# A change to a kernel

A Trainium2 kernel in raw Bass. Each change is traced through the code before it is run; then its result is given, and at the end why.

## The inputs

From the reference program:

~~~python
D_MODEL = 1024
BATCH = 1
SEQ = 512
DEPTH = 1
DEC_BATCH = 8
DEC_SEQ = 4
PAST_LEN = 4096
PAGE_SIZE = 128
N_BRANCH = 4
BRANCH_W = D_MODEL // N_BRANCH
GDN_H = 4
GDN_DK = 64
GDN_DV = BRANCH_W // GDN_H
HG_H = 4
HG_DK = 64
HG_DV = BRANCH_W // HG_H
SSD_H = 8
SSD_P = BRANCH_W // SSD_H
SSD_N = 64
SSD_G = 2
ML_H = 4
ML_DK = 64
ML_DV = BRANCH_W // ML_H
CONV_K = 4
CHUNK = 64
D_FF = -(-8 * D_MODEL // (3 * 256)) * 256
EPS = 1e-6
NEG = -1e30
GDN_CONV_W = 2 * GDN_H * GDN_DK + GDN_H * GDN_DV
SSD_CONV_W = SSD_H * SSD_P + 2 * SSD_G * SSD_N
IN_SPLITS = (GDN_CONV_W, GDN_H * GDN_DV, GDN_H, GDN_H,
             HG_H * HG_DK, HG_H * HG_DK, HG_H * HG_DV, HG_H * HG_DV,
             SSD_H * SSD_P, SSD_CONV_W, SSD_H,
             ML_H * ML_DK, ML_H * ML_DK, ML_H * ML_DV, ML_H * ML_DV, ML_H, ML_H,
             N_BRANCH * D_MODEL)
kernel_name = 'hybrid_gdn_hgrn2_ssd_mlstm_step'
~~~

The reference program's inputs, by name, type and shape:

~~~text
x_prompt: float32 [1, 512, 1024]
x_sample: float32 [8, 4, 1024]
c_prompt: float32 [1, 1024]
c_sample: float32 [8, 1024]
state_gdn: float32 [1, 8, 4, 64, 64]
state_gdn_conv: float32 [1, 8, 3, 768]
state_hgrn: float32 [1, 8, 4, 64, 64]
state_ssd: float32 [1, 8, 8, 64, 32]
state_ssd_conv: float32 [1, 8, 3, 512]
state_mlstm_c: float32 [1, 8, 4, 64, 64]
state_mlstm_n: float32 [1, 8, 4, 64]
state_mlstm_m: float32 [1, 8, 4]
ada_w: float32 [1, 1024, 6144]
ada_b: float32 [1, 6144]
norm1_w: float32 [1, 1024]
norm2_w: float32 [1, 1024]
w_in: float32 [1, 1024, 7960]
gdn_conv_w: float32 [1, 4, 768]
gdn_conv_b: float32 [1, 768]
gdn_a_log: float32 [1, 4]
gdn_dt_bias: float32 [1, 4]
gdn_norm_w: float32 [1, 64]
hg_lb_logits: float32 [1, 256]
hg_norm_w: float32 [1, 64]
ssd_conv_w: float32 [1, 4, 512]
ssd_conv_b: float32 [1, 512]
ssd_a_log: float32 [1, 8]
ssd_dt_bias: float32 [1, 8]
ssd_d: float32 [1, 8]
ssd_norm_w: float32 [1, 256]
ml_b_i: float32 [1, 4]
ml_b_f: float32 [1, 4]
ml_norm_w: float32 [1, 64]
w_branch: float32 [1, 4, 256, 1024]
w_out: float32 [1, 1024, 1024]
ffn_w_in: float32 [1, 1024, 5632]
ffn_w_out: float32 [1, 2816, 1024]
final_norm_w: float32 [1024]
~~~

## The kernel

This version passes the check below. Parts that the changes do not touch are left out, as marked.

~~~python
from contextlib import ExitStack
import numpy as np
import concourse.bass as bass
from concourse import mybir
F32 = mybir.dt.float32
F32R = mybir.dt.float32r
U32 = mybir.dt.uint32
ALU = mybir.AluOpType
ACT = mybir.ActivationFunctionType
AX = mybir.AxisListType
P = 128
D = 1024
KD = D // P
T = 512
B0, C0, SCR = 5120, 8704, 11264
NB, ND = 8, 4
NS = NB * ND
TA = T + NS
HN = TA // 2
# ... lines 20 to 27 left out
MIX_ORDER = [0, 1, 2, 9, 10, 4, 5, 6, 11, 12, 13]
EARLY = 2 * len(MIX_ORDER)
MIX_ORDER += [8, 14]
Z_ORDER = [3, 7]
GROUP_COLS = [0, 256, 512, 768, 1032, 1288, 1544, 1800, 2056, 2312, 2568, 2832, 3088, 3344, 3600]
C_GB, C_GA, C_DT, C_MI, C_MF, C_GATE = 1024, 1028, 2824, 3856, 3860, 3864
GQ, GK, GV, GZ, HQ, HF, HI, HG, SZ, SX, SB, SC, MQ, MK, MV, MO = 0, 2, 4, 6, 8, 10, 12, 14, 16, 18, 20, 21, 22, 24, 26, 28
# ... lines 35 to 47 left out
M_FFA = M_WOUT + KD
# ... lines 49 to 51 left out
V_ADAB, V_N1, V_N2, V_NF, V_GCW, V_GCB, V_SCW, V_SCB, V_1 = 0, 48, 56, 64, 72, 96, 102, 118, 122
V_SN, V_GN, V_HN, V_MN, V_2 = 122, 124, 125, 126, 127
# ... lines 54 to 74 left out
class Chain:
    def __init__(self, sem, stages):
        self.sem, self.stages = sem, stages
        self.at = {(t, name): n for n, (t, name, _) in enumerate(stages)}
    def begin(self, eng, t, name):
        n = self.at[(t, name)]
        if n:
            eng.wait_ge(self.sem, n)
    def after(self, eng, t, name):
        eng.wait_ge(self.sem, self.at[(t, name)] + 1)
# ... lines 85 to 149 left out
def blocks_of(t):
    return [slice(0, DK), slice(DK, P)] if t < NT else [slice(0, NS)]
SEQUENCE = []
# ... lines 153 to 155 left out
SEQUENCE += [("mix", _n) for _n in range(EARLY, 2 * len(MIX_ORDER))]
# ... lines 157 to 167 left out
TILE_DONE = [RESULT[(u, 3)] + 1 for u, (kind, v) in enumerate(SEQUENCE) if kind == "mix"]
READ_OF = {g: (u, part) for (u, part), g in RESULT.items()}
def units_through(f):
    return TILE_DONE[2 * MIX_ORDER.index(f // 2) + f % 2]
# ... lines 172 to 201 left out
def cost(name, engine, t=0):
# ... lines 203 to 208 left out
def shared_order(chains):
    free = {"pe": 0.0, "dve": 0.0, "act": 0.0}
    at = {c: 0 for c in chains}
    when = {}
    ready = {c: 0.0 for c in chains}
    out, unit, part_, evac = [], 0, 0, []
# ... lines 215 to 221 stand in the diff
        for c in chains:
            if at[c] >= len(chains[c]):
                continue
            t, name, eng = chains[c][at[c]]
            needs = [when.get(("x", n[1]) if n[0] == "x" else n) for n in NEEDS.get((c, t, name), [])]
            if None in needs:
# ... lines 228 to 231 left out
                best, best_rank = (start, c, t, name, eng), rank
        if evac:
            start = max(free["act"], evac[0][0])
            if best is None or start <= best[0]:
                best = (start, "x", evac[0][1], "read", "act")
        late, freed = when.get(("s", NT, "s_statec")), when.get(("x", ADA_READ[6]))
# ... lines 238 to 244 stand in the diff
                if best is None or start <= best[0]:
                    best = (start, "x", split, ("lo" if side else "hi") + str(e), eng)
        if unit < UNITS:
            kind, v = SEQUENCE[unit]
            bank = part_ % 2 if kind == "mix" else 0 if kind == "ada" else 1
            needs = [("x", BANK_FREE[(unit, bank)])] if BANK_FREE[(unit, bank)] else []
            if kind == "turn":
                needs.append(("x", ADA_READ[v]))
            if kind == "mix":
                needs.append(("lo", v, part_ // 2))
            behind = kind == "mix" and v >= EARLY
            filler = unit >= EARLY
            known = all(n in when for n in needs) and not (behind and late is None)
            start = max([free["pe"]] + [when.get(n, 0.0) for n in needs] + ([late + 4.0] if behind and late else []))
# ... lines 259 to 268 left out
        if c == "x" and name == "read":
            free[eng] = start + 0.5
            when[("x", t + 1)] = free[eng]
            evac.pop(0)
        elif c == "x" and eng != "pe":
            free[eng] = start + 0.7
            when[(name[:2], split, stage_ // 2)] = free[eng] + 0.1
            stage_ += 1
            if stage_ == 4:
                split, stage_ = split + 1, 0
        elif c == "x":
            kind, v = SEQUENCE[t]
            free[eng] = start + {"mix": 1.55, "ada": 0.9, "turn": 0.9}[kind]
            if kind == "mix" and part_ % 2:
                when[("half", v, part_ // 2)] = free[eng] + 0.1
# ... lines 284 to 288 left out
        else:
            free[eng] = start + cost(name, eng, t)
            ready[c] = free[eng] + 0.1
            when[(c, t, name)] = ready[c]
# ... lines 293 to 298 left out
def trunk(nc, A, O):
    ctx = ExitStack()
    with ctx:
        ctx.enter_context(nc.allow_non_contiguous_dma(reason="state vectors, a few KB"))
        def sb(name, shape):
            return ctx.enter_context(nc.sbuf_tensor(name, shape, F32))
        def sem(name):
            return ctx.enter_context(nc.semaphore(name))
        ps = ctx.enter_context(nc.psum_tensor("ps", [P, 8, 512], F32))
        cst = sb("cst", [P, K_N])
        vt = sb("vt", [P, V_2])
        mod = sb("mod", [P, 6 * KD, NB + 1])
        coef = sb("coef", [P, KD, NB + 1])
# ... lines 312 to 337 left out
        guards = [nc.sbuf_tensor(name, shape, F32) for name, shape in twice]
        ring, hT, pj, scr, _ = (g.__enter__() for g in guards)
        for g in reversed(guards):
            g.__exit__(None, None, None)
        ring_parts, hT_parts, pj_parts, scr_parts, h_hi = (ctx.enter_context(nc.sbuf_tensor(name + "_parts", shape, F32R)) for name, shape in twice)
# ... lines 343 to 345 left out
        ada_rows = part(4744, 2048)
# ... lines 347 to 351 left out
        wx_hi = ctx.enter_context(nc.sbuf_tensor("wx_hi", [P, 2, 512], F32R))
        vrow = part(4488, 2 * P).rearrange("p (a c) -> p a c", a=2)
# ... lines 354 to 368 left out
        S_h1, S_h2, S_h3 = (part(C0 + 2048 + P * n, P).rearrange("k (p v) -> k p v", p=2) for n in range(3))
        hKdV_s = part(C0 + 2048, 512)
        hKd, hV = hKdV_s[:, 0:256], hKdV_s[:, 256:512]
        h_Ue = part(C0, 2048)
        hrow2 = part(C0 + 1600, 512)
        h_lo = hT_parts[:, :, :]
        w_hi, w_lo = ([scr_parts[:, B0 + (2 * e + q) * PIECE:B0 + (2 * e + q + 1) * PIECE] for e in range(2)] for q in range(2))
# ... lines 376 to 383 stand in the diff
        f_lo = [pj_parts[:, 8 + i, :] for i in range(KF)]
        wb_slot = [kg[:, :, :].rearrange("p a n -> p (a n)")[:, 0:KD * P].rearrange("p (n c) -> p n c", c=P),
                   pj[:, 22:24, :].rearrange("p a n -> p (a n)")[:, 0:KD * P].rearrange("p (n c) -> p n c", c=P)]
        rms = [[Er[:, :], Vr[:, :]]] + [[pj[:, f, :], pj[:, f + 1, :]] for f in (0, 2, 8)]
        gates = [pj[:, f, :] for f in GBUF] + [Er[:, :], Vr[:, :]]
        def piece(m):
# ... lines 390 to 407 left out
        sum_groups = cst[:, K_SUM:K_SUM + NB + 1]
# ... lines 409 to 414 left out
        d_cst, d_vec, d_x, d_c, d_wsm, d_row, d_hist, d_st = (sem(n) for n in
            ("d_cst", "d_vec", "d_x", "d_c", "d_wsm", "d_row", "d_hist", "d_st"))
        d_q = {n: sem(f"d_q_{n}") for n in ("gdn", "hgrn", "ssd", "mlstm")}
        d_wb = [sem("d_wb0"), sem("d_wb1")]
        d_xout, d_xin = sem("d_xout"), sem("d_xin")
        d_tail_g, d_tail_s = sem("d_tail_g"), sem("d_tail_s")
        w_split_hi, w_split = sem("w_split_hi"), sem("w_split")
        w_done = sem("w_done")
        gate_read = sem("gate_read")
# ... lines 424 to 430 stand in the diff
        rms_ready, branch_ready = sem("rms_ready"), sem("branch_ready")
        merged = sem("merged")
        squared, summed = sem("squared"), sem("summed")
        y_ready, y_done, y_act, y_dve = (sem(n) for n in ("y_ready", "y_done", "y_act", "y_dve"))
        w_in_slot = [sem(f"w_in_slot{n}") for n in range(R)]
        w_used = sem("w_used")
        zeroed, c_clear = sem("zeroed"), sem("c_clear")
        x_done, x_read = sem("x_done"), sem("x_read")
        tile_read = sem("tile_read")
        lin_done, lin_read = sem("lin_done"), sem("lin_read")
        stored = sem("stored")
        pre_s, gdn_s, hgrn_s, rest_s, mid_s = sem("pre"), sem("gdn"), sem("hgrn"), sem("rest"), sem("mid")
# ... lines 443 to 446 left out
        pre = Chain(pre_s, [(0, n, e) for n, e in pre])
# ... lines 448 to 458 left out
        phases = [("ada1", 8), ("window", len(MIX_ORDER) + 16), ("z", len(Z_ORDER)), ("gate", 16), ("wout", 4), ("ffa", 22), ("ffb", 16)]
# ... lines 460 to 484 left out
        def _(sp):
# ... lines 486 to 492 left out
            def load(kind, slot, idx):
                full = ring[:, slot, :]
                if kind in ("ada1", "ada2", "mixer", "z", "wout"):
                    src = kp({"ada1": "ada_w", "ada2": "ada_w", "mixer": "w_in", "z": "w_in", "wout": "w_out"}[kind])
                    if kind in ("mixer", "z"):
                        c0 = GROUP_COLS[(MIX_ORDER if kind == "mixer" else Z_ORDER)[idx]]
                    else:
                        c0 = idx * 256 + (2048 if kind == "ada2" else 0)
                    dst = full.rearrange("p (k c) -> p k c", k=KD)
                    for h in range(2):
                        sp.dma_start(dst[:, 4 * h:4 * h + 4, :], src[:, 4 * h:4 * h + 4, bass.ds(c0, 256)]).then_inc(w_in_slot[slot], 16)
                elif kind == "gate":
                    dst = full.rearrange("p (k e c) -> p k e c", k=KD, e=2)
                    for e in range(2):
                        c0 = C_GATE + (2 * (idx % 2) + e) * D + idx // 2 * P
                        sp.dma_start(dst[:, :, e, :], kp("w_in")[:, :, c0:c0 + P]).then_inc(w_in_slot[slot], 16)
                elif kind == "ffa":
# ... lines 510 to 517 left out
            def vectors():
                rows = lambda a, n: A[a].rearrange("o (r c) -> (o r) c", c=P)
                for name, at, n in (("ada_b", V_ADAB, 48), ("norm1_w", V_N1, 8), ("norm2_w", V_N2, 8),
                                    ("gdn_conv_b", V_GCB, 6), ("ssd_conv_b", V_SCB, 4)):
                    sp.dma_start(vrow[at:at + n, 0, :], rows(name, n)).then_inc(d_vec, 16)
                sp.dma_start(vrow[V_NF:V_NF + 8, 0, :], A["final_norm_w"].rearrange("(r c) -> r c", c=P)).then_inc(d_vec, 16)
                sp.dma_start(vrow[V_GCW:V_GCW + 24, 0, :], A["gdn_conv_w"].rearrange("o k (r c) -> (o k r) c", c=P)).then_inc(d_vec, 16)
                sp.dma_start(vrow[V_SCW:V_SCW + 16, 0, :], A["ssd_conv_w"].rearrange("o k (r c) -> (o k r) c", c=P)).then_inc(d_vec, 16)
                sp.dma_start(vrow[0:2, 1, :], rows("ssd_norm_w", 2)).then_inc(d_vec, 16)
                for n, name in enumerate(("gdn_norm_w", "hg_norm_w", "ml_norm_w")):
                    for h in range(2):
                        sp.dma_start(vrow[2 + n:3 + n, 1, h * DK:(h + 1) * DK], A[name]).then_inc(d_vec, 16)
                sp.dma_start(hrow[0:1, 256:264], A["ssd_d"]).then_inc(d_vec, 16)
                sp.dma_start(hrow[0:1, 0:256], A["hg_lb_logits"]).then_inc(d_vec, 16)
# ... lines 532 to 540 left out
            for at, c0, w in ((R_G, C_GA, 4), (R_S, C_DT, 8), (R_M, C_MF, 4), (R_B, C_GB, 4), (R_I, C_MI, 4)):
                sp.dma_start(wsm[:, :, at:at + w], kp("w_in")[:, :, c0:c0 + w]).then_inc(d_wsm, 16)
# ... lines 543 to 548 left out
            for n in range(8, len(loads)):
# ... lines 550 to 553 left out
                else:
                    sp.wait_ge(x_done, last_unit[(held, hidx)] + 1)
# ... lines 556 to 601 left out
            for idx in range(counts["gate"]):
                if idx < 2:
                    sp.wait_ge(x_done, TILE_DONE[EARLY + 2 * idx + 1])
# ... lines 605 to 618 left out
                if idx in (5, 6):
                    p = idx - 5
                    for q in range(2):
                        store(O[16][0, :, 2 * p + q].rearrange("b k -> k b"), Q_n[q * DK:(q + 1) * DK, p, :])
                        store(O[8][0, 0, 2 * p + q].unsqueeze(1), S_n[q * DK:(q + 1) * DK, p, 0:1])
                if idx == 7:
                    store(O[9][0].rearrange("o h -> h o"), MTr[R_M:R_M + 4, T - 1:T])
                    store(O[17][0].rearrange("b h -> h b"), MTr[R_M:R_M + 4, T + ND - 1:TA:ND])
# ... lines 627 to 662 left out
        def _(pool):
# ... lines 664 to 672 left out
            for chain, name, tl, po, so, d in ((gdn, "g_tailc", g_tail, O[3], O[11], d_tail_g), (rest, "s_tailc", s_tail, O[6], O[14], d_tail_s)):
                chain.after(pool, PRE, name)
                pool.dma_start(po[0, 0], tl[NS - 3:NS, :]).then_inc(d, 16)
                for b in range(NB):
                    r0 = NS + ND * b + 1
                    pool.dma_start(so[0, b], tl[r0:r0 + 3, :]).then_inc(d, 16)
        @block.tensor
        def _(pe):
            def mm(out, lhsT, rhs, start=True, stop=True):
                return pe.matmul(out, lhsT, rhs, start=start, stop=stop, skip_group_check=True)
            def tr(out, in_):
                n = in_.shape[0]
                return pe.transpose(out, in_, ident[0:n, 0:n])
            pe.wait_ge(d_cst, 16)
            pre.begin(pe, 0, "ct")
            for k in range(KD):
                last = tr(ps[:, 5, (NB + 1) * k:(NB + 1) * (k + 1)], ctok(pj)[0:NB + 1, k * P:(k + 1) * P])
            last.then_inc(pre_s, 1)
            def ada_rows_of(out, slot):
                for k in range(KD):
# ... lines 693 to 698 stand in the diff
                pre.begin(pe, 0, f"x{d}")
                for a in range(NT):
                    tr(ps[:, 0, a * P:(a + 1) * P], xtok(pj)[:, a, d * P:(d + 1) * P])
                tr(ps[:, 1, 0:NS], xstok(pj)[:, d * P:(d + 1) * P]).then_inc(pre_s, 1)
                landed(pe, d % R, d)
                ada_rows_of(ps[:, (2, 3, 6, 7)[d // 2], d % 2 * 256:d % 2 * 256 + 256], d % R).then_inc(w_used, 1)
                pre.begin(pe, 0, f"ss{d}")
# ... lines 706 to 718 stand in the diff
                    last = mm(ps[:, 4 + h, 0:HN], ones, pair_buf[d % 2][:, h * HN:(h + 1) * HN], d == 0, d == KD - 1)
                last.then_inc(summed, 1)
            def three(out, wh, wl, hi, lo, start, stop):
                mm(out, wh, hi, start, False)
                mm(out, wl, hi, False, False)
                return mm(out, wh, lo, False, stop)
            def unit_part(u, part_):
                kind, v = SEQUENCE[u]
                bank = part_ % 2 if kind == "mix" else 0 if kind == "ada" else 1
                if (part_ < 2 if kind == "mix" else part_ == 0) and BANK_FREE[(u, bank)]:
                    pe.wait_ge(x_read, BANK_FREE[(u, bank)])
                if kind == "mix":
# ... lines 731 to 737 stand in the diff
                        c = slice(h * HN, (h + 1) * HN)
                        last = three(ps[:, bank, 0:HN], wh[:, k % 4, :], wl[:, k % 4, :], h_hi[:, k, c], h_lo[:, k, c], k == 0, k == KD - 1)
                    if part_ == 1:
                        last.then_inc(x_half, 1)
                elif kind == "ada":
                    n = load_of[("ada2", 2 * v + part_)]
                    landed(pe, n % R, n)
                    last = ada_rows_of(ps[:, bank, part_ * 256:(part_ + 1) * 256], n % R)
                else:
                    pe.wait_ge(x_read, ADA_READ[v])
                    for c in range(4):
                        last = mm(ps[:, bank, c * 9:(c + 1) * 9], rstd[:, c * P:(c + 1) * P], sum_groups)
                if (u, part_) in RESULT:
                    last.then_inc(x_done, 1)
            def pick(h, n):
                return ident[0:NR, h:h + 1].to_broadcast([NR, n])
# ... lines 754 to 757 left out
            def half(q):
                return slice(q * DK, (q + 1) * DK)
            def block(t, j, b):
                return slice((t + j) * P + b * DK, (t + j) * P + (b + 1) * DK)
            def tails(feats, hist, bank):
                for n in range(len(feats)):
                    tr(ps[:, bank + 1, 256 + n * 24:256 + (n + 1) * 24], hist[0:3 * NB, n * P:(n + 1) * P])
                for n, f in enumerate(feats):
                    last = tr(ps[0:2 * NS, bank + n // 4, (n % 4) * P:(n % 4 + 1) * P], pj[:, f, T - NS:TA])
                return last
            def q_products(bank, col, Qt, qs):
                for p in range(2):
                    for b in range(NB):
                        for q in range(2):
                            at = col + p * NS + ND * b
                            last = mm(ps[half(q), bank + q, at:at + ND], Qt[half(q), p, b, :], qs[half(q), p, ND * b:ND * b + ND],
                                      False, p == 1 and b == NB - 1)
                return last
            def gdn_samples_pe():
                B0_, B1_ = ps[:, 4, :], ps[:, 5, :]
                t, w, l = NT, NS, NS
                c = slice(T, TA)
# ... lines 780 to 784 left out
                for p in range(2):
                    tr(B0_[0:w, p * P:(p + 1) * P], pj[:, GK + p, c])
                    tr(B0_[0:w, 256 + p * P:256 + (p + 1) * P], pj[:, GV + p, c])
# ... lines 788 to 845 left out
                for p in range(2):
                    last = tr(B0_[0:w, p * P:(p + 1) * P], g_sk[:, p * w:(p + 1) * w])
# ... lines 848 to 1126 left out
            def rest_pe():
# ... lines 1128 to 1135 left out
                for n in range(3):
                    rest.begin(pe, PRE, f"s_rcol{n}")
                    for t in range(2 * n, min(2 * n + 2, NT + 1)):
                        c0, w = t * P, (P if t < NT else NS)
# ... lines 1140 to 1222 left out
                for t in range(NT + 1):
# ... lines 1224 to 1257 left out
                    else:
# ... lines 1259 to 1263 left out
                        outputs(t, 2, on, v(bD), S_n, Q_n[:, :, :].unsqueeze(3).to_broadcast([P, 2, NB, DK]), f(bQ), 256).then_inc(rest_s, 1)
# ... lines 1265 to 1281 left out
            for chain, t, name, engine in order:
                if engine == "pe" and chain == "x":
                    unit_part(t, int(name[-1]))
                elif engine == "pe":
                    next(gens[chain])
            def product(m, bank, hi, lo, start=True, stop=True, at=None, tiles_split=None, tiles=act_split):
                pe.wait_ge(w_split, (m if at is None else at) + 1)
                wh, wl = parts(m)
                n = len(hi)
                for k in range(n):
                    if tiles_split is not None:
                        pe.wait_ge(tiles, tiles_split + k + 1)
                    for h in range(2):
                        c = slice(h * HN, (h + 1) * HN)
                        o = ps[:, bank + h, 0:HN]
                        mm(o, wh[:, k, :], hi[k][:, c], start and k == 0, False)
                        mm(o, wl[:, k, :], hi[k][:, c], False, False)
                        last = mm(o, wh[:, k, :], lo[k][:, c], False, stop and k == n - 1)
                last.then_inc(w_done, 1)
            h_parts = [h_hi[:, k, :] for k in range(KD)], [h_lo[:, k, :] for k in range(KD)]
            for k in range(M_WOUT + LAG):
# ... lines 1303 to 1306 left out
                if 2 <= k < 6:
                    n = k - 2
                    mid.begin(pe, 0, f"o_ss{n}")
                    for f in range(2):
                        for h in range(2):
                            last = mm(ps[:, 4 + 2 * f + h, 0:HN], ones if n == 2 else b64, rms[n][f][:, h * HN:(h + 1) * HN])
                    last.then_inc(mid_s, 1)
                if k >= M_GATE + LAG:
# ... lines 1315 to 1322 left out
                    for h in range(2):
                        for kk in range(2):
                            last = mm(ps[:, 4 + 2 * (j % 2) + h, 0:HN], wb_slot[d % 2][:, 2 * n + kk, :],
                                      pj[:, BR[2 * n + kk], h * HN:(h + 1) * HN], kk == 0, kk == 1)
# ... lines 1327 to 1348 left out
            for k in range(KD):
                pe.wait_ge(act_split, KD + 2 + k)
                for e in range(2):
                    wh, wl = parts(M_FFA + e)
                    for h in range(2):
                        c = slice(h * HN, (h + 1) * HN)
                        last = three(ps[:, 4 * e + h, 0:HN], wh[:, k, :], wl[:, k, :], h_hi[:, k, c], h_lo[:, k, c], k == 0, k == KD - 1)
# ... lines 1356 to 1362 left out
            def ffb(d, par, kind):
                if kind == "later":
                    pe.wait_ge(tile_read, d + (tiles_before["ffb"] - 1))
                for e in range(2):
                    c = slice(11 * e, 11 * e + 11)
# ... lines 1368 to 1377 left out
            def turn(t, bank, k0=0):
                w = P if t < NT else NS
                for k in range(k0, KD):
                    if t == 0:
                        pe.wait_ge(y_ready, k + 1)
                    last = tr(ps[0:w, bank + k // 4, (k % 4) * P:(k % 4 + 1) * P], xT[:, k, t * P:t * P + w])
# ... lines 1384 to 1396 left out
                pe.wait_ge(y_act, t - 2)
                pe.wait_ge(y_dve, t - 2)
                turn(t, Y_BANK[t])
        @block.scalar
        def _(act):
            pre.begin(act, 0, "silc")
# ... lines 1403 to 1409 stand in the diff
                    ada_out((d - 3) // 2)
                pre.begin(act, 0, f"xc{d}")
                act.activation(xT0[:, d, 0:T], ps[:, 0, :], ACT.Copy)
                act.activation(xT0[:, d, T:TA], ps[:, 1, 0:NS], ACT.Copy)
                act.drain().then_inc(pre_s, 1)
            act.wait_ge(w_used, KD)
            ada_out(3)
            def rsqrt(chain, name, dst, src, scale):
# ... lines 1418 to 1420 left out
                act.drain()
                act.activation(dst, dst, ACT.Exp, scale=-0.5)
                act.drain().then_inc(chain.sem, 1)
            two = lambda b: b.rearrange("p (h n) -> p h n", h=2)
            rsqrt(pre, "rs1", two(rstd[:, :]), ps[:, 4:6, 0:HN], 1.0 / D)
            def weights_high(i, e):
# ... lines 1427 to 1437 stand in the diff
            act.wait_ge(normed, 1)
            act.activation(h_hi[:, :, T:TA], hT[:, :, T:TA], ACT.Copy).then_inc(h_split_hi, 1)
            for k in range(KD):
                act.wait_ge(normed, k + 2)
                act.activation(h_hi[:, k, 0:T], hT[:, k, 0:T], ACT.Identity, bias=mod[:, k, 0:1]).then_inc(h_split_hi, 1)
            act.drain().then_inc(pre_s, 1)
            def read_group(g):
                act.wait_ge(x_done, g + 1)
                u, part_ = READ_OF[g]
                kind, v = SEQUENCE[u]
                if kind == "mix":
                    f, h = 2 * MIX_ORDER[v // 2] + v % 2, part_ % 2
                    if f == SZ:
                        act.wait_ge(q_out["ssd"], 128)
                    act.activation(pj[:, f, h * HN:(h + 1) * HN], ps[:, h, 0:HN], ACT.Copy).then_inc(x_read, 1)
                elif kind == "ada":
                    act.activation(rstd[:, 0:512], ps[:, 0, :], ACT.Copy).then_inc(x_read, 1)
                else:
                    c0 = 16 + 4 * v
                    act.activation(mod[:, c0:c0 + 4, :].rearrange("p c b -> p (c b)"), ps[:, 1, 0:36], ACT.Copy).then_inc(x_read, 1)
            def gdn_act():
# ... lines 1459 to 1462 left out
                for n in range(4):
                    gdn.begin(act, PRE, f"g_l2r{n}")
                    x = part(2176 + 544 * n, TA)
                    act.activation(two(x), ps[:, 4:6, 0:HN], ACT.Ln, bias=colp[:, 3:4])
# ... lines 1467 to 1469 left out
                for t in PAIRS:
# ... lines 1471 to 1475 left out
                    act.activation(gT[0:w, 0:n4], ps[0:w, 4, 0:n4], ACT.Copy).then_inc(gdn_s, 1)
                    yield
                    for n in levels_of(t)[1:]:
                        gdn.begin(act, t, f"g_xc{n}")
                        act.activation(gX[0:w, 0:n4], ps[0:w, 4, 0:n4], ACT.Copy).then_inc(gdn_s, 1)
                        yield
                    gdn.begin(act, t, "g_skc")
                    if t < NT:
                        act.activation(g_w[:, 0:256], ps[:, 4, P:P + 256], ACT.Copy)
                        act.activation(g_sk.rearrange("k (j b x) -> k b j x", j=2, b=2),
                                       ps[:, 4:6, :].rearrange("k b (a x) -> k b a x", x=P)[:, :, 0:4:3, :], ACT.Copy)
                        act.drain().then_inc(gdn_s, 1)
                    else:
                        act.activation(g_sk[:, 0:2 * w], ps[:, 4, 0:2 * w], ACT.Copy).then_inc(gdn_s, 1)
# ... lines 1490 to 1527 left out
            def rest_act():
                rest.begin(act, PRE, "s_whi")
                act.wait_ge(d_wsm, 80)
                act.activation(wsm_hi, wsm, ACT.Copy).then_inc(rest_s, 1)
# ... lines 1532 to 1535 left out
                act.activation(two(Vr[0:32, :]), ps[R_I:P, 2:4, 0:HN], ACT.Sigmoid)
# ... lines 1537 to 1568 left out
            def high(m, at=None, n_at=None):
# ... lines 1570 to 1573 left out
                hi, _ = parts(m)
                act.activation(hi, src, ACT.Copy).then_inc(w_split_hi, 1)
# ... lines 1576 to 1579 left out
            def z_out(m):
                act.wait_ge(w_done, m + 1)
                act.wait_ge(q_out[("gdn", "hgrn")[m // 2]], 64)
                act.activation(two(pj[:, Z_TILES[m], :]), ps[:, 2 * (m % 2):2 * (m % 2) + 2, 0:HN], ACT.Copy).then_inc(gate_read, 1)
            def gate_out(k):
# ... lines 1585 to 1587 left out
                act.activation(two(gates[k % len(gates)]), ps[:, 2 * (k % 2):2 * (k % 2) + 2, 0:HN], ACT.Sigmoid).then_inc(gate_read, 1)
            def merged_high(d):
                act.wait_ge(merged, d + 1)
                act.activation(m_hi[d], merged_t(pj, d), ACT.Copy).then_inc(act_hi, 1)
            for z in (SZ, SZ + 1):
                act.activation(pj[:, z, :], pj[:, z, :], ACT.Silu).then_inc(z_ready, 1)
            act.drain()
            for z in (MO, MO + 1):
                act.activation(pj[:, z, :], pj[:, z, :], ACT.Sigmoid).then_inc(z_ready, 1)
            for m in range(M_GATE + 2):
# ... lines 1598 to 1603 left out
                if n >= 0:
                    mid.begin(act, 0, f"o_rs{n}")
                    for f in range(2):
                        act.activation(two(rms[n][f]), ps[:, 4 + 2 * f:6 + 2 * f, 0:HN], ACT.Ln,
# ... lines 1608 to 1615 left out
            for z in (GZ, GZ + 1, HG, HG + 1):
                act.activation(pj[:, z, :], pj[:, z, :], ACT.Silu).then_inc(z_ready, 1)
# ... lines 1618 to 1633 left out
            rsqrt(mid, "rs2", two(rstd[:, :]), ps[:, 4:6, 0:HN], 1.0 / D)
            act.wait_ge(normed, KD + 2)
            act.activation(h_hi[:, :, T:TA], hT[:, :, T:TA], ACT.Copy).then_inc(high_done, 1)
            for k in range(KD):
                act.wait_ge(normed, KD + k + 3)
                act.activation(h_hi[:, k, 0:T], hT[:, k, 0:T], ACT.Identity, bias=mod[:, 24 + k, 0:1]).then_inc(high_done, 1)
            def ff_act(i, r, last=False):
                e = r % 2
                m = M_FFA + 2 * ((r + 1) % R) if not last else M_FFB
                for q in range(2):
                    at = i * 2 + (M_FFA + 2 + q)
                    high(m + q, at=at, n_at=i + (first["ffa"] + 1) if not last else None)
                    if q == 0:
                        act.wait_ge(w_done, i * 2 + (M_FFA + 1))
                        act.wait_ge(lin_read, i + (4 * KD - 1))
                        act.activation(two(pair_buf[e][:, :]), ps[:, 2 * e:2 * e + 2, 0:HN], ACT.Silu).then_inc(tile_read, 1)
# ... lines 1650 to 1653 left out
            for k in range(8):
                act.activation(f_hi[k], pj[:, 8 + k, :], ACT.Copy).then_inc(act_hi, 1)
            ff_act(KF - 1, 1, last=True)
            mid.after(act, 0, "ffac")
            for k in range(8, KF):
                act.activation(f_hi[k], pj[:, 8 + k, :], ACT.Copy).then_inc(act_hi, 1)
# ... lines 1660 to 1664 left out
            rsqrt(mid, "rs3", two(rstd[:, :]), ps[:, 4:6, 0:HN], 1.0 / D)
            mid.after(act, 0, "colc3")
            for t in range(NT + 1):
                w = P if t < NT else NS
                act.wait_ge(y_done, t + 1)
                act.activation(ytok(pj, t)[:, 0:512], ps[0:w, Y_BANK[t], :], ACT.Identity, scale=coef[0:w, 0, t:t + 1]).then_inc(y_act, 1)
        @block.vector
        def _(dve):
            MUL, ADD, SUB = ALU.mult, ALU.add, ALU.subtract
            def tt(out, a, b, op):
                r = dve.tensor_tensor(out, a, b, op)
                dve.drain()
                return r
# ... lines 1678 to 1689 left out
            def done(chain):
                dve.drain().then_inc(chain.sem, 1)
# ... lines 1692 to 1700 left out
            done(pre)
            for d in range(KD):
                pre.begin(dve, 0, f"sq{d}")
                dve.tensor_tensor(hT[:, d, :], xT0[:, d, :], xT0[:, d, :], MUL).then_inc(pre_s, 1)
            def ada_bias(c0, c1):
                return vt[:, V_ADAB + c0:V_ADAB + c1].unsqueeze(2).to_broadcast([P, c1 - c0, 9])
# ... lines 1707 to 1716 stand in the diff
                tt(coef[:, :, :], coef[:, :, :], vt[:, w0:w0 + KD].unsqueeze(2).to_broadcast([P, KD, 9]), MUL)
            def normalise_samples(x, c0):
# ... lines 1719 to 1738 stand in the diff
            normalise(xT0, 0)
            dve.wait_ge(h_split_hi, 1)
            dve.tensor_tensor(h_lo[:, :, T:TA], hT[:, :, T:TA], h_hi[:, :, T:TA].bitcast(F32), SUB).then_inc(h_split, 1)
            for k in range(KD):
                if k + 1 < KD:
                    normalise(xT0, k + 1)
                dve.wait_ge(h_split_hi, k + 2)
                dve.scalar_tensor_tensor(out=h_lo[:, k, 0:T], in0=hT[:, k, 0:T], scalar=mod[:, k, 0:1],
                                         in1=h_hi[:, k, 0:T].bitcast(F32), op0=ADD, op1=SUB).then_inc(h_split, 1)
            def tail_copies(feats, bank, tl, spad):
# ... lines 1749 to 1754 left out
                for m, f in enumerate(feats):
                    dve.tensor_copy(sp7[:, m, :, 3:7], pj[:, f, T:TA].rearrange("p (b t) -> p b t", t=ND))
            def conv(f, acc, hist7, w_, b_):
                sa = acc[:, T:TA].rearrange("p (b t) -> p b t", t=ND)
# ... lines 1759 to 1788 left out
            def rest_pre():
# ... lines 1790 to 1792 left out
                dve.tensor_tensor(wsm_lo, wsm, wsm_hi.bitcast(F32), SUB).then_inc(rest_s, 1)
# ... lines 1794 to 1796 left out
                ts(two(z), ps[0:NR, 2:4, 0:HN], colp[0:NR, 0:1], cst[0:NR, K_SGN:K_SGN + 1], ADD, MUL)
# ... lines 1798 to 1801 left out
                ts(t1, e, 1.0, 1.0, ADD, SUB)
                tt(t1, e, t1, SUB)
                tt(ln, ln, t1, ADD)
# ... lines 1805 to 1815 left out
                m4 = slice(R_M, R_M + 4)
                iv = t2
                cp(two(iv[R_M:NR, :]), ps[R_I:P, 2:4, 0:HN])
# ... lines 1819 to 1823 left out
                cp(isq[:, :, 1:5], iv[m4, T:TA].rearrange("p (b t) -> p b t", t=ND))
                dve.memset(fsq, -BIG)
                dve.drain()
                cp(fsq[:, :, 1:5], t1[m4, T:TA].rearrange("p (b t) -> p b t", t=ND))
# ... lines 1828 to 1831 left out
                cp(MTr[m4, T:TA].rearrange("p (b t) -> p b t", t=ND), osq.rearrange("p (b t) -> p b t", t=5)[:, :, 1:5])
                dve.tensor_copy(mp[m4, DK:T].rearrange("p (n l) -> p n l", l=DK),
                                MTr[m4, DK - 1:T - 1:DK].unsqueeze(2).to_broadcast([4, T // DK - 1, DK]))
                dve.tensor_copy(mp[m4, T:TA].rearrange("p (b t) -> p b t", t=ND), isq[:, :, 0:1].to_broadcast([4, NB, ND]))
# ... lines 1836 to 1839 left out
                tt(rs[m4, :], Rr[m4, :], iv[m4, :], SUB)
                tt(Rr[m4, :], Rr[m4, :], MTr[m4, :], SUB)
                tt(Er[0:NR, :], Rr[0:NR, :], mp, ADD)
                for c0, n, l in ((0, T // DK, DK), (T, NB, ND)):
                    v = lambda b: b[0:NR, c0:c0 + n * l].rearrange("p (n l) -> p n l", l=l)
                    dve.tensor_tensor(v(rk), v(Rr)[:, :, l - 1:l].to_broadcast([NR, n, l]), v(rs), SUB)
# ... lines 1846 to 1852 left out
                for n in range(3):
                    rest.begin(dve, PRE, f"s_rcolc{n}")
                    for t in range(2 * n, min(2 * n + 2, NT + 1)):
                        w = P if t < NT else NS
                        for r0, c0, m in ((R_G, T_G, 4), (R_S, T_S, 8), (R_M, T_M, 4)):
# ... lines 1858 to 1921 left out
            def decays(t, w, D, bank, row, chain):
# ... lines 1923 to 1928 left out
                dve.tensor_tensor(D4, D4, neg(t).unsqueeze(1).to_broadcast([w, 4, l]), ADD).then_inc(chain.sem, 1)
# ... lines 1930 to 2010 left out
            def gdn_dve():
                yield from gdn_pre()
                for t in PAIRS:
# ... lines 2014 to 2037 left out
                    for q in range(2):
                        own = cols[:, t:t + 2, 0, T_G + q:T_G + 4:2].unsqueeze(3).to_broadcast([P, 2, 2, DK])
                        side = lambda x: x[:, q * 256:(q + 1) * 256].rearrange("m (j p l) -> m j p l", j=2, p=2)
                        dve.tensor_tensor(side(gD), side(ps[:, 4, :]), own, SUB)
                    dve.drain()
                    dve.tensor_tensor(D_, D_, neg(t).unsqueeze(1).to_broadcast([P, 8, DK]), ADD).then_inc(gdn_s, 1)
# ... lines 2044 to 2322 left out
            def low(m, at=None):
                _, src = piece(m)
                hi, lo = parts(m)
                dve.wait_ge(w_split_hi, (m if at is None else at) + 1)
                dve.tensor_tensor(lo, src, hi.bitcast(F32), SUB).then_inc(w_split, 1)
            for m in range(3):
                low(m)
            for n in range(4):
                gate_t = (GZ, HG, SZ, MO)[n]
                mid.begin(dve, 0, f"o_sq{n}")
                if n == 2:
                    dve.wait_ge(z_ready, 2)
# ... lines 2335 to 2349 left out
            for n in range(4):
                gate_t = (GZ, HG, SZ, MO)[n]
                if n != 2:
                    dve.wait_ge(z_ready, (6, 8, 2, 4)[n])
# ... lines 2354 to 2359 left out
            def merged_low(d):
                dve.wait_ge(act_hi, d + 1)
                dve.tensor_tensor(m_lo[d], merged_t(pj, d), m_hi[d].bitcast(F32), SUB).then_inc(act_split, 1)
# ... lines 2363 to 2412 left out
            dve.tensor_tensor(h_lo[:, :, T:TA], hT[:, :, T:TA], h_hi[:, :, T:TA].bitcast(F32), SUB).then_inc(act_split, 1)
            for k in range(KD):
# ... lines 2415 to 2417 left out
                dve.scalar_tensor_tensor(out=h_lo[:, k, 0:T], in0=hT[:, k, 0:T], scalar=mod[:, 24 + k, 0:1],
                                         in1=h_hi[:, k, 0:T].bitcast(F32), op0=ADD, op1=SUB).then_inc(act_split, 1)
            def ff_dve(i, r, last=False):
# ... lines 2421 to 2427 left out
                dve.tensor_tensor(two(out), two(pair_buf[e][:, :]), ps[:, 4 + 2 * e:6 + 2 * e, 0:HN], MUL).then_inc(lin_read, 1)
# ... lines 2429 to 2431 left out
            def ff_low(k):
                dve.wait_ge(act_hi, KD + k + 1)
                dve.tensor_tensor(f_lo[k], pj[:, 8 + k, :], f_hi[k].bitcast(F32), SUB).then_inc(act_split, 1)
# ... lines 2435 to 2455 left out
            for t in range(NT + 1):
                w = P if t < NT else NS
                dve.wait_ge(y_done, t + 1)
                dve.tensor_scalar(ytok(pj, t)[:, 512:1024], ps[0:w, Y_BANK[t] + 1, :], coef[0:w, 0, t:t + 1], None, MUL).then_inc(y_dve, 1)
# ... lines 2460 to 2501 left out
~~~

## The check

Each version is built for the chip and then run in the instruction-level simulator with its race detector on. The run must end, and the outputs must be finite and agree with the reference within bounds. A version can fail by a data race, a semaphore race, a deadlock, NaN or inf, wrong values, a read of memory that it has not written, or a refusal by the build. The simulator fills memory that was never written with NaN and refuses most reads of bytes that still belong to an earlier tile.

## Change 1, to the kernel above

~~~diff
--- before.py
+++ after.py
@@ -215,7 +215,7 @@
     mix_tiles = [u for u, (kind, _) in enumerate(SEQUENCE) if kind == "mix"]
     split, stage_ = 1, 0
     for e in range(2):
-        when[("lo", 0, e)] = 0.0
+        when[("lo", 0, e)] = when[("half", -1, e)] = 0.0
     left = {c: sum(cost(name, eng, t) + 0.1 for t, name, eng in stages) for c, stages in chains.items()}
     while unit < UNITS or any(at[c] < len(chains[c]) for c in chains):
         best = None
@@ -238,7 +238,7 @@
         late = max(late, freed + LOADED) if late is not None and freed is not None else None
         if split < (EARLY if late is None else len(mix_tiles)):
             e, side = stage_ // 2, stage_ % 2
-            need = ("hi", split, e) if side else ("half", split - 1, e)
+            need = ("hi", split, e) if side else ("half", split - (1 if split == len(mix_tiles) - 1 else 2), e)
             if need in when:
                 eng = "dve" if side else "act"
                 start = max(free[eng], when[need], late if split >= EARLY else 0.0)
@@ -376,8 +376,10 @@
         def mix_weights(i, e):
             n, c = load_of[("mixer", i // 2)], i % 2
             return (b[:, n % R, :].rearrange("p (k c) -> p k c", k=KD)[:, 4 * e:4 * e + 4, c * P:(c + 1) * P] for b in (ring, ring_parts))
-        def mix_hi(e):
-            return wx_hi[:, e, :].rearrange("p (k c) -> p k c", c=P)
+        last_tile = 2 * len(MIX_ORDER) - 1
+        def mix_hi(i, e):
+            b = wx_hi[:, e, :] if i % 2 == 0 or i == last_tile else pj_parts[:, MO + e, 0:512]
+            return b.rearrange("p (k c) -> p k c", c=P)
         m_hi = [pj_parts[:, f, :] for f in MERGED_HI]
         m_lo = [pj_parts[:, f, :] for f in MERGED]
         f_hi = [pj_parts[:, i, :] for i in range(8)] + [h_hi[:, i, :] for i in range(8)] + [h_lo[:, i, :] for i in range(KF - 16)]
@@ -424,7 +426,7 @@
         act_hi, act_split = sem("act_hi"), sem("act_split")
         normed = sem("normed")
         high_done = sem("high_done")
-        z_ready = sem("z_ready")
+        z_ready, rows_out = sem("z_ready"), sem("rows_out")
         q_out = {n: sem(f"q_out_{n}") for n in ("ssd", "gdn", "hgrn", "mlstm")}
         x_split_hi, x_split, x_half = sem("x_split_hi"), sem("x_split"), sem("x_half")
         h_split_hi, h_split = sem("h_split_hi"), sem("h_split")
@@ -693,6 +695,10 @@
                     g = k % 4
                     last = mm(out[32 * g:32 * g + 32], cT[:, k, :], ring[:, slot, k * 256:(k + 1) * 256], k < 4, k >= 4)
                 return last
+            def turn_rows(b):
+                pe.wait_ge(rows_out, b + 1)
+                for c in range(4 * b, 4 * b + 4):
+                    mm(ps[:, 2, c * 9:(c + 1) * 9], ada_rows[:, c * P:(c + 1) * P], sum_groups)
             pe.wait_ge(d_x, 32)
             pre.after(pe, 0, "ctc")
             for d in range(KD):
@@ -706,13 +712,14 @@
                 for h in range(2):
                     last = mm(ps[:, 4 + h, 0:HN], ones, hT[:, d, h * HN:(h + 1) * HN], d == 0, d == KD - 1)
                 last.then_inc(pre_s, 1)
+                if d in (4, 6):
+                    turn_rows(d // 2 - 2)
+            turn_rows(2)
+            turn_rows(3)
+            pe.wait_ge(d_vec, 16 * 17)
             pre.begin(pe, 0, "turn1")
-            pe.wait_ge(d_vec, 16 * 17)
             tr(ps[:, 1, 0:V_1], vrow[0:V_1, 0, :])
-            tr(ps[:, 1, V_1:V_2], vrow[0:V_2 - V_1, 1, :])
-            for c in range(16):
-                last = mm(ps[:, 0, c * 9:(c + 1) * 9], ada_rows[:, c * P:(c + 1) * P], sum_groups)
-            last.then_inc(pre_s, 1)
+            tr(ps[:, 1, V_1:V_2], vrow[0:V_2 - V_1, 1, :]).then_inc(pre_s, 1)
             def sum_squares(d, n):
                 pe.wait_ge(squared, n + d + 1)
                 for h in range(2):
@@ -731,7 +738,7 @@
                     e, h = part_ // 2, part_ % 2
                     if h == 0:
                         pe.wait_ge(x_split, 2 * v + e + 1)
-                    wh, (_, wl) = mix_hi(e), mix_weights(v, e)
+                    wh, (_, wl) = mix_hi(v, e), mix_weights(v, e)
                     for k in range(4 * e, 4 * e + 4):
                         if v == 0 and h == 0:
                             pe.wait_ge(h_split, k + 2)
@@ -1403,7 +1410,7 @@
             act.wait_ge(d_c, 32)
             act.activation(ctok(pj)[0:NB + 1, :], ctok(pj)[0:NB + 1, :], ACT.Silu).then_inc(pre_s, 1)
             def ada_out(b):
-                act.activation(ada_rows[:, b * 512:(b + 1) * 512], ps[:, (2, 3, 6, 7)[b], :], ACT.Copy)
+                act.activation(ada_rows[:, b * 512:(b + 1) * 512], ps[:, (2, 3, 6, 7)[b], :], ACT.Copy).then_inc(rows_out, 1)
             for d in range(KD):
                 if d in (3, 5, 7):
                     act.wait_ge(w_used, d - 1)
@@ -1427,11 +1434,12 @@
                 raw, _ = mix_weights(i, e)
                 n = load_of[("mixer", i // 2)]
                 landed(act, n % R, n)
-                if i and e == 0:
-                    act.wait_ge(x_half, i)
-                elif i:
-                    act.wait_ge(x_done, TILE_DONE[i - 1])
-                act.activation(mix_hi(e), raw, ACT.Copy).then_inc(x_split_hi, 1)
+                user = i - 1 if i == last_tile else i - 2
+                if user >= 0 and e == 0:
+                    act.wait_ge(x_half, user + 1)
+                elif user >= 0:
+                    act.wait_ge(x_done, TILE_DONE[user])
+                act.activation(mix_hi(i, e), raw, ACT.Copy).then_inc(x_split_hi, 1)
             for e in range(2):
                 weights_high(0, e)
             pre.begin(act, 0, "norm1")
@@ -1707,10 +1715,10 @@
             for e in range(2):
                 raw, lo = mix_weights(0, e)
                 dve.wait_ge(x_split_hi, e + 1)
-                dve.tensor_tensor(lo, raw, mix_hi(e).bitcast(F32), SUB).then_inc(x_split, 1)
+                dve.tensor_tensor(lo, raw, mix_hi(0, e).bitcast(F32), SUB).then_inc(x_split, 1)
             pre.begin(dve, 0, "mod1")
             cp(vt[:, :], ps[:, 1, 0:V_2])
-            tt(mod[:, 0:16, :], ps[:, 0, 0:144].rearrange("p (c b) -> p c b", b=9), ada_bias(0, 16), ADD)
+            tt(mod[:, 0:16, :], ps[:, 2, 0:144].rearrange("p (c b) -> p c b", b=9), ada_bias(0, 16), ADD)
             done(pre)
             def coefficients(w0, c0):
                 ts(coef[:, :, :], mod[:, c0 + KD:c0 + 2 * KD, :], 1.0, None, ADD)
@@ -1719,20 +1727,15 @@
                 hs = hT[:, :, T:TA]
                 h4 = hs.rearrange("p k (b t) -> p k b t", t=ND)
                 tt(hs, x[:, :, T:TA], rstd[:, T:TA].unsqueeze(1).to_broadcast([P, KD, NS]), MUL)
-                for b in range(NB):
-                    c = slice(ND * b, ND * b + ND)
-                    dve.tensor_tensor(hs[:, :, c], hs[:, :, c], coef[:, :, 1 + b:2 + b].to_broadcast([P, KD, ND]), MUL)
-                dve.drain()
-                for b in range(NB):
-                    c = slice(ND * b, ND * b + ND)
-                    dve.tensor_tensor(hs[:, :, c], hs[:, :, c], mod[:, c0:c0 + KD, 1 + b:2 + b].to_broadcast([P, KD, ND]), ADD)
+                tt(h4, h4, coef[:, :, 1:9].unsqueeze(3).to_broadcast([P, KD, NB, ND]), MUL)
+                dve.tensor_tensor(h4, h4, mod[:, c0:c0 + KD, 1:9].unsqueeze(3).to_broadcast([P, KD, NB, ND]), ADD)
             def normalise(x, k):
                 dve.scalar_tensor_tensor(out=hT[:, k, 0:T], in0=x[:, k, 0:T], scalar=coef[:, k, 0:1], in1=rstd[:, 0:T],
                                          op0=MUL, op1=MUL).then_inc(normed, 1)
             def weights_low(i, e):
                 raw, lo = mix_weights(i, e)
                 dve.wait_ge(x_split_hi, 2 * i + e + 1)
-                dve.tensor_tensor(lo, raw, mix_hi(e).bitcast(F32), SUB).then_inc(x_split, 1)
+                dve.tensor_tensor(lo, raw, mix_hi(i, e).bitcast(F32), SUB).then_inc(x_split, 1)
             coefficients(V_N1, 0)
             normalise_samples(xT0, 0)
             dve.drain().then_inc(normed, 1)
~~~

### Trace

1. The hunks, in order.
   - `shared_order`: seeds `("half", -1, e)` at 0. A split now needs half `split - 2`, or `split - 1` for the last tile.
   - `mix_hi(i, e)`: even tiles and tile 25 use `wx_hi`. Other odd tiles use `pj_parts[:, 28 + e, 0:512]`.
   - New semaphore `rows_out`.
   - `turn_rows(b)` on PE: four matmuls per block into bank 2, columns 36b to 36b+35. It is called after d=4, after d=6 and twice after the loop. "turn1" keeps only the two transposes into bank 1.
   - `unit_part`, `weights_high` and `weights_low` pass the tile index, and the reuse waits follow `user`.
   - "mod1" reads bank 2 instead of bank 0.
   - `normalise_samples`: sixteen small operations become two 4-D ones.

2. Tile numbering. `MIX_ORDER` holds 11 + 2 = 13 groups, so there are 26 tiles and `last_tile` is 25. `EARLY` is 22. Group 14, tiles 24 and 25, yields f = 28 and 29, the MO tiles. The new buffer therefore lies where tiles 24 and 25 will be evacuated.

3. Is a hi buffer overwritten while still in use?
   - Tile 0 takes `wx_hi` and tile 1 takes MO; neither has a user, and a negative `user` skips the waits.
   - Tile 2 takes `wx_hi` with user 0: e=0 waits `x_half` 1, e=1 waits `TILE_DONE[0]`.
   - Tile 13 takes MO with user 11: `x_half` 12 and `TILE_DONE[11]`.
   - Tile 23 takes MO with user 21. Tile 24 takes `wx_hi` with user 22.
   - Tile 25 takes `wx_hi` with user 24: `x_half` 25 and `TILE_DONE[24]`.
   - `x_half` rises once per mix tile, at part 1, after both column halves of e=0 have been multiplied. Value user+1 thus means that every e=0 matmul of the user is finished, since the Trainium skill's TensorE page states that matmuls complete in program order. DVE's read of the same hi precedes through `x_split`, which PE awaited. The reuse is covered.

4. Does evacuating tile 24 into `pj[:, 28]` hit a live hi? The last hi there belongs to tile 23. ACT writes after `x_done` of tile 24, whose matmuls follow all of tile 23's. Tile 25 would have been the victim, and the `i == last_tile` clause keeps it in `wx_hi`. Closed.

5. Can tile 1's hi land on something still live in pj? `ctok`, `xtok` and `xstok` are pj views.
   - Their PE reads end with x7. ACT reaches tile 1's split only after the `h_hi` loop, whose last wait is `normed` 9. That follows x7, and also every `normalise(xT0, k)`, so these DVE reads of `xT0` are complete wherever it lies.
   - Do stores or state loads touch MO? `read_group` waits `q_out["ssd"]` for SZ, and `z_out` waits the gdn and hgrn counters for GZ and HG. Nothing comparable guards MO, which suggests that no state buffer is there. The layouts of `xT0`, the histories and the mlstm state are left out, so this cannot be confirmed; no printed line places them in MO.

6. Does the new scheduling create a deadlock?
   - At split 1 the need is `("half", -1, e)`, seeded. At split 2 it is half 0; at 24, half 22; at 25, half 24. These are exactly the tiles that `weights_high` waits on. A hi is ordered only after the corresponding PE half is placed, so the queues agree.
   - For e=1, `("half", v, 1)` is set at part 3, the same part `TILE_DONE` counts.
   - The split also waits for its ring load. Tile 2g now waits while tile 2g-2 runs, one tile earlier than before. That blocks only if the load's slot is held by a unit still ahead in PE's order. R and the load order are left out; no printed count shows such a holder.
   - Low parts overwrite the raw weights in the ring slot, as before, and each tile reads its own c half. Splitting two tiles ahead does not touch another tile's columns.

7. PE preamble. `ada_out(0)` runs on ACT at d=3 after `w_used` 2, `ada_out(1)` at d=5, `ada_out(2)` at d=7, and `ada_out(3)` after `w_used` 8.
   - `turn_rows(0)` after ss4 needs `rows_out` 1, given before xc3. `turn_rows(1)` after ss6 needs 2, given before xc5. Blocks 2 and 3 need 3 and 4; ACT's conditions `w_used` 6 and 8 are met by PE work already issued. There is no cycle.
   - `rows_out` has one incrementing engine, and each increment is attached to the activation itself, so it is a completion signal.

8. Bank 2. It held ada rows of d=0 and d=1, and `ada_out(0)` has read it before `rows_out` 1.
   - Later `ada_out` calls read banks 3, 6 and 7, so no engine reads bank 2 while PE writes it. Later `ada_rows_of` calls write banks 6 and 7 from d=4.
   - Columns run 0 to 143. Each matmul is a complete group with start set. The PSUM page says that this clears bits, not data, so earlier columns survive.
   - The DVE read in "mod1" waits for the turn1 increment, on a transpose issued after all sixteen matmuls. Removing the bank 0 matmuls removes no needed count: there is still one `pre_s` increment.
   - The next user of bank 2 visible is the small projection of `rest`, which consumes h, produced on DVE after "mod1". Its PE lines are left out, but the data dependency orders it.

9. Moved `d_vec` wait. It still precedes both `vrow` transposes, and `sum_groups` is covered by `d_cst`. `pre.begin` still guards bank 1 against xc7. Nothing is lost.

10. `normalise_samples`. `h4` is [128, 8, 8, 4] with steps 544, 4, 1. `coef[:, :, 1:9]` broadcast on t has steps 9, 1, 0.
    - Three free dimensions also appear in `side(gD)` with a broadcast `own`, so the form is expressible. Token 4b+t gets column 1+b, matching the old slices.
    - `tt` drains after the first two operations. The ADD has no drain inside, but `dve.drain().then_inc(normed, 1)` follows at the printed call. The old ADD loop ended without one as well, so the second caller sees the same tail.

11. Types. `pj_parts` is F32R, written by ACT Copy, read by DVE through `bitcast(F32)` and by PE as stationary operand: [128, 4, 128], 512 of 544 columns, in bounds.

12. Weighing. No printed line leads to a failure. The riskiest new access is the hi of odd tiles in the MO tiles of pj. `TILE_DONE[user]`, `x_half` and the `last_tile` exception close it against mix traffic, and `normed` 9 against preamble readers. The residual risk is an unseen tenant of those tiles, which could be a data race. The forecast is a pass.

Verdict before the run: it passes the check (chance of passing: 77 in 100).

### Result

The version passed the check.

## Why change 1 passed

A near version failed with a data race:

~~~text
PsumBankConflict: PSUM bank conflict (core 0): Activation READ(ps) and the earlier PE WRITE(ps) both use PSUM bank 5, partitions 0-31, and nothing orders them: the earlier instruction is PE instruction #144 and engine Activation is only synchronized with PE instructions through #136.
Prior Instruction I-760 :  PE Matmult out=[dt.float32@ps_set+2967:[[4096, 128], [1, 9]]] in=[dt.float32@cst_set+969:[[1490, 128], [1, 9]], dt.float32@scr_set+6664:[[11264, 128], [1, 128]]] start_tensor_calc=False stop_tensor_calc=True tile_size=(128, 128) tile_position=(0, 0) 
[cut]
~~~

From that version to this one:

~~~diff
--- before.py
+++ after.py
@@ -699,5 +699,5 @@
                 pe.wait_ge(rows_out, b + 1)
                 for c in range(4 * b, 4 * b + 4):
-                    mm(ps[:, 5, HN + c * 9:HN + (c + 1) * 9], ada_rows[:, c * P:(c + 1) * P], sum_groups, False)
+                    mm(ps[:, 2, c * 9:(c + 1) * 9], ada_rows[:, c * P:(c + 1) * P], sum_groups)
             pe.wait_ge(d_x, 32)
             pre.after(pe, 0, "ctc")
@@ -1719,5 +1719,5 @@
             pre.begin(dve, 0, "mod1")
             cp(vt[:, :], ps[:, 1, 0:V_2])
-            tt(mod[:, 0:16, :], ps[:, 5, HN:HN + 144].rearrange("p (c b) -> p c b", b=9), ada_bias(0, 16), ADD)
+            tt(mod[:, 0:16, :], ps[:, 2, 0:144].rearrange("p (c b) -> p c b", b=9), ada_bias(0, 16), ADD)
             done(pre)
             def coefficients(w0, c0):
~~~

The likeliest place to break was the bank that takes the early row turns. In the near version `turn_rows` wrote `ps[:, 5, HN + c * 9:...]`, beside the sums of squares. PE gives the last of those sums its `pre_s` increment, then issues `turn_rows(2)` and `turn_rows(3)`.

The message fits. Offset 2967 is 5·512 + 272 + 135, and 6664 is 4744 + 15·128, so I-760 is c = 15. Activation is synchronized through #136, and #144 is eight matmuls later: c = 8 to 15. The Activation read is not named; likely it is `rsqrt(pre, "rs1", ..., ps[:, 4:6, 0:HN], ...)`, whose columns are disjoint from the written ones. The message, and the Trainium skill's PSUM page, decide by bank and 32-partition quadrant, not by column.

With `ps[:, 2, c * 9:(c + 1) * 9]` that read meets no turn. `ada_out(0)` has finished with bank 2 before `rows_out` 1, which `pe.wait_ge(rows_out, b + 1)` awaits, and DVE reads bank 2 in "mod1" after the later transpose increments `pre_s`. The previous kernel used bank 0, with its turns before that increment.

On a chip. No chip run of this version is shown, and a pass in the simulator leaves that open.

The trace in hindsight. The forecast was right. Step 8 decided it: bank 2 is free after `ada_out(0)`, and the DVE read follows all sixteen turns. Recounted: 26 tiles, `EARLY` 22, tile 25 reuses `wx_hi` after tile 24, `normed` reaches 9, `rows_out` 4, columns 0 to 143. Step 5 (tenants of the MO tiles), step 6 (R and load order), step 8 (the next PE user of bank 2) and step 9 (the place of "turn1" in the chain) rested on left-out lines. The pass settles, for the simulator, the tenant doubt and the ring-slot doubt. Step 12 ranked the MO tiles above the bank choice, while the near version's run shows the bank choice failing.

To carry over. When matmuls are issued after a semaphore increment that releases a reader, and PE does not first wait for that reader, check that their output shares no PSUM bank and quadrant with that reader; disjoint columns do not separate them.
